# A change to a kernel

A Trainium2 kernel in Tile. Each change is traced through the code before it is run; then its result is given, and at the end why.

## The inputs

From the reference program:

~~~python
D_MODEL = 1024
BATCH = 1
SEQ = 1024
DEPTH = 2
GRID_W = 64
CTX_LEN = 256
N_MIXERS = 4
Q_BLOCK = 128
ROPE_BASE = 10000.0
EPS = 1e-6
NEG_INF = -1e30
GQA_HEADS = 16
GQA_KV_HEADS = 4
GQA_HEAD_DIM = 64
MLA_HEADS = 16
MLA_NOPE_DIM = 64
MLA_ROPE_DIM = 32
MLA_V_DIM = 64
MLA_Q_LORA = 384
MLA_KV_LORA = 256
DIFF_HEADS = 8
DIFF_HEAD_DIM = 64
NA_HEADS = 16
NA_HEAD_DIM = 64
NA_ROWS = 8
NA_COLS = 16
NA_QROWS = Q_BLOCK // GRID_W
FFN_DIM = 2816
kernel_name = 'hybrid_prefix_dit_trunk'
_drawn_inputs = setup_inputs
def setup_inputs(seed: int = 0) -> dict:
    key = jax.random.key(seed)
    ks = iter(jax.random.split(key, 32))
    D = D_MODEL
    def nrm(shape, scale=1.0):
        return jax.random.normal(next(ks), shape, jnp.float32) * scale
    def gain(shape):
        return 1.0 + nrm(shape, 0.02)
    la, lb, lc, ld = (len(range(m, DEPTH, N_MIXERS)) for m in range(N_MIXERS))
    gqa_in = (GQA_HEADS + 2 * GQA_KV_HEADS) * GQA_HEAD_DIM
    mla_in = MLA_Q_LORA + MLA_KV_LORA + MLA_ROPE_DIM
    return {
        'x': nrm((BATCH, SEQ, D)),
        'c': nrm((BATCH, D)),
        'ctx': nrm((BATCH, CTX_LEN, D)),
        'c_ctx': nrm((D,)),
        'ada_w': nrm((DEPTH, D, 6 * D), 0.5 * D ** -0.5),
        'ada_b': nrm((DEPTH, 6 * D), 0.02),
        'norm1_g': gain((DEPTH, D)),
        'norm2_g': gain((DEPTH, D)),
        'ffn_w_up': nrm((DEPTH, D, 2 * FFN_DIM), D ** -0.5),
        'ffn_conv_w': nrm((DEPTH, 3, 2 * FFN_DIM), 3 ** -0.5),
        'ffn_conv_b': nrm((DEPTH, 2 * FFN_DIM), 0.02),
        'ffn_w_down': nrm((DEPTH, FFN_DIM, D), FFN_DIM ** -0.5),
        'gqa_w_in': nrm((la, D, gqa_in), D ** -0.5),
        'gqa_q_norm_g': gain((la, GQA_HEAD_DIM)),
        'gqa_k_norm_g': gain((la, GQA_HEAD_DIM)),
        'gqa_w_out': nrm((la, GQA_HEADS * GQA_HEAD_DIM, D), (GQA_HEADS * GQA_HEAD_DIM) ** -0.5),
        'mla_w_in': nrm((lb, D, mla_in), D ** -0.5),
        'mla_q_norm_g': gain((lb, MLA_Q_LORA)),
        'mla_kv_norm_g': gain((lb, MLA_KV_LORA)),
        'mla_w_uq': nrm((lb, MLA_Q_LORA, MLA_HEADS * (MLA_NOPE_DIM + MLA_ROPE_DIM)), MLA_Q_LORA ** -0.5),
        'mla_w_ukv': nrm((lb, MLA_KV_LORA, MLA_HEADS * (MLA_NOPE_DIM + MLA_V_DIM)), MLA_KV_LORA ** -0.5),
        'mla_w_out': nrm((lb, MLA_HEADS * MLA_V_DIM, D), (MLA_HEADS * MLA_V_DIM) ** -0.5),
        'diff_w_in': nrm((lc, D, 3 * D), D ** -0.5),
        'diff_lambda': nrm((lc, 4, DIFF_HEAD_DIM), 0.1),
        'diff_subln_g': gain((lc, 2 * DIFF_HEAD_DIM)),
        'diff_w_out': nrm((lc, D, D), D ** -0.5),
        'na_w_in': nrm((ld, D, 3 * D), D ** -0.5),
        'na_rpb': nrm((ld, NA_HEADS, 2 * NA_ROWS - 1, 2 * NA_COLS - 1), 0.05),
        'na_w_out': nrm((ld, D, D), D ** -0.5),
        'final_norm_g': gain((D,)),
    }
def setup_inputs(seed=0):
    import zlib
    import numpy as np
    out = dict(_drawn_inputs(seed))
    spreads = {}
    factors = {'ctx': 5.872,
     'norm1_g': 8.0,
     'norm2_g': 6.404,
     'ffn_conv_b': 6.96,
     'gqa_q_norm_g': 8.0,
     'gqa_k_norm_g': 8.0,
     'mla_q_norm_g': 8.0,
     'mla_kv_norm_g': 8.0,
     'final_norm_g': 2.922}
    for name, (base, spread) in spreads.items():
        noise = np.random.default_rng([zlib.crc32(name.encode()), seed]).standard_normal(out[name].shape)
        drawn = base * np.exp(spread * noise) if base else spread * noise
        out[name] = jnp.asarray(drawn.astype(out[name].dtype))
    for name, factor in factors.items():
        out[name] = (out[name] * factor).astype(out[name].dtype)
    return out
~~~

## The kernel

This version passes the check below. Parts that the changes do not touch are left out, as marked.

~~~python
import heapq
import numpy as np
from contextlib import ExitStack
import concourse.bass as bass
import concourse.tile as tile
from concourse import mybir
from concourse.masks import make_identity
F32 = mybir.dt.float32
F32R = mybir.dt.float32r
BF16 = mybir.dt.bfloat16
AF = mybir.ActivationFunctionType
ALU = mybir.AluOpType
# ... lines 13 to 15 left out
P = 128
D = 1024
NX = 1024
NC = 256
NT = NX + NC
DC = D // P
GRID_W = 64
EPS = 1e-6
MROW_WAIT = 2.5
TAIL_WAIT = 4.0
PO_WAIT = 0.3
# ... lines 27 to 32 stand in the diff
DOWN1 = 13.5
ADA0 = (0, 3)
ADAP = 6.0
ADA1P = 12.0
PACE1 = 0.9
PIN = ("act", "dve", "pool")
PINB = ()
CTXW = 4.0
SILW = 3.5
PAIRS = (4,)
FFN = 2816
FC = FFN // P
ROPE_BASE = 10000.0
XB = [(0, 512, 0), (512, 1024, 0)]
CB = [(1024, 1280, 1)]
SPLIT = ((0, NX), (NX, NT))
# ... lines 49 to 56 left out
class Wide:
    def __init__(self, x, c):
        self.x, self.c = x, c
    def __getitem__(self, idx):
# ... lines 61 to 63 left out
        a, b = cols.start or 0, NT if cols.stop is None else cols.stop
# ... lines 65 to 68 left out
class Emitter:
# ... lines 70 to 74 left out
    def spawn(self, gen, delay=0.0):
        self.n += 1
        heapq.heappush(self.q, (self.now + delay, self.n, gen))
        self._run()
# ... lines 79 to 102 left out
def build(ctx, tc, A, out):
    nc = tc.nc
    class Engine:
        def __init__(self, name, eng):
            self.name, self.eng = name, eng
        def __getattr__(self, op):
            fn = getattr(self.eng, op)
# ... lines 110 to 115 left out
    em = Emitter()
    cp = ctx.enter_context(tc.tile_pool(name="const", bufs=1))
    wp = ctx.enter_context(tc.tile_pool(name="weights", bufs=3))
    bp = ctx.enter_context(tc.tile_pool(name="blocks", bufs=30))
    sp = ctx.enter_context(tc.tile_pool(name="small", bufs=3))
    ps = ctx.enter_context(tc.tile_pool(name="psum", bufs=2, space=PSUM))
    dr = ctx.enter_context(tc.tile_pool(name="dram", bufs=1, space=DRAM))
# ... lines 123 to 140 left out
    def pp(dt=F32):
        return bp.tile([P, 1024], dt, tag="pp", name=nm("pp"), bufs=4)
    def s2(dt=F32):
        return bp.tile([P, 512], dt, tag="s2", name=nm("s2"), bufs=4)
    def pD():
        return ps.tile([P, 1024], F32, tag="D", name=nm("psD"), bufs=2)
# ... lines 147 to 150 left out
    def load(dst, src):
        return tc.keep_in_program_order(nc.sync.dma_start(dst, src))
    def store(dst, src):
        nc.sync.dma_start(dst, src)
    def f(ap):
        return ap.bitcast(F32)
    def mm(o, l, r, start=True, stop=True, tp=None, more=False):
        n = r.shape[-1]
        if r.dtype == F32:
            c = max(4 * n, 4 * l.shape[-1]) / 2400.0 * (1.0 if tp is None else 0.5 if l.shape[-1] == 64 else 0.28)
        elif r.dtype == F32R:
# ... lines 162 to 195 left out
    order = [("w_in", 8, 1024), ("w_in", 9, 1024)]
# ... lines 197 to 239 left out
    def mm3(o, wh, wl, xh, xl, first=True, last=True, more=False):
        mm(o, wh, xh, first, False, more=more)
        mm(o, wh, xl, False, False, more=more)
        mm(o, wl, xh, False, last, more=more)
    def gemm(o, w, K, xh, xl, t0, t1, woff=0, wst=P, M=P, ks=None):
        wh, wl = w
# ... lines 246 to 249 left out
    def ada_group(i, g, pace):
# ... lines 251 to 258 left out
        acc = None
        for k in range(DC):
            raws, nxt = nxt, (fetch(k + 1) if pace == 0 and k + 1 < DC else None)
            yield pace
            acc = acc or pB()
# ... lines 264 to 280 left out
    def ada_slow(i, pace):
        for g in range(3):
            tot = blk()
            for k in range(0, DC, 2):
# ... lines 285 to 291 left out
                acc = pB()
# ... lines 293 to 314 left out
    class Norm:
# ... lines 316 to 325 left out
        def add(self, src, t0, t1, c=None):
            n = t1 - t0
            if t0 not in self.acc:
                self.acc[t0] = s2()
                act.activation(self.acc[t0][:, :n], src[:, t0:t1], AF.Square)
            else:
                sq = s2()
                act.activation(sq[:, :n], src[:, t0:t1], AF.Square)
                eng = pool if self.spread and self.cnt[t0] % 2 else dve
                eng.tensor_tensor(self.acc[t0][:, :n], self.acc[t0][:, :n], sq[:, :n], ALU.add)
            self.cnt[t0] += 1
        def finish(self, t0, t1, kind, wait=1.5):
            assert self.cnt[t0] == self.C
            n = t1 - t0
            nt = n // P
            acc = self.acc.pop(t0)
            yield wait
            ss = pB()
            for i in range(nt):
                mm(ss[:, i:i + 1], acc[:, i * P:(i + 1) * P], ones[:, 0:1])
            r = rstd(ss[:, :nt], nt, self.inv)
            bc = s4()
            dve.tensor_copy(bc[:, :n].rearrange("p (a b) -> p a b", b=P),
                            r[:, :nt].unsqueeze(2).to_broadcast([P, nt, P]))
            yield 1.8
            rb = pB()
            for i in range(nt):
                tr(rb[:, i * P:(i + 1) * P], bc[:, i * P:(i + 1) * P])
            yield 0.2
            before = self.order[:self.order.index(t0)]
            while not self.gate() or any(self.done[b] < self.C for b in before):
                yield 0.3
            for c in self.seq(t0):
                self.produce(c, t0, t1, kind, rb[:, :n])
                self.done[t0] += 1
                yield self.pace * n / 512
        def ready(self, t0, c=None):
            return self.done[t0] > (self.C - 1 if c is None else c)
    def modulated(src, i, which, blocks, w=NT):
# ... lines 365 to 367 left out
        def produce(c, t0, t1, kind, rb):
# ... lines 369 to 382 left out
            eng = dve if c % 2 else pool
            eng.tensor_tensor(hl[c][:, t0:t1], t[:, :n], f(hh[c][:, t0:t1]), ALU.subtract)
        return Norm(DC, 1.0 / D, blocks, produce), hh, hl
    def halves(norm_src, i, which, blocks):
        src = norm_src
        full = len(blocks) == 3
        st = {}
        H = dict(hh=[None] * DC, hl=[None] * DC, T=[None] * 4)
        gh, gl = [], []
        tt, tu = [None] * 4, [None] * 4
        def cut(hi, lo, t, eng):
            act.copy(hi, t)
            eng.tensor_tensor(lo, t, f(hi), ALU.subtract)
# ... lines 396 to 434 left out
        norm = Norm(DC, 1.0 / D, blocks, produce)
        norm.order = [0, NX, 512] if full else [0, 512]
        norm.seq = lambda t0: (0, 4, 1, 5, 2, 6, 3, 7) if t0 == 512 else range(DC)
        return norm, H
    def proj_ps(full=True):
# ... lines 440 to 442 left out
        if full:
            bl.append((b[:, 0:256], NX, NT))
        return d, b, bl
    def first_tiles(norm, keys, hh, hl, blocks, full, done):
        wts = [weight(*k) for k in keys]
        pss = [proj_ps(full) for _ in keys]
        for bi, (t0, t1, _) in enumerate(blocks):
            for k in range(DC):
                em.until(lambda: norm.ready(t0, k))
# ... lines 452 to 455 left out
    def unit_max(u, pace):
        nq, full = u["nq"], u["full"]
# ... lines 458 to 461 left out
        for h in range(2):
            kap = u["ak"][h]
            for qp in range(0, nqt, 2):
                bc = pB()
                for dq in range(2):
                    qap = u["aq"][h][:, (qp + dq) * P:(qp + dq + 1) * P]
                    mm(bc[:, dq * 256:(dq + 1) * 256], qap, kap[:, NX:NT])
                dst = mx[:, h * nqt + qp:h * nqt + qp + 2, 2] if full else m[:, h * nqt + qp:h * nqt + qp + 2]
                dve.reduce_max(dst, bc.rearrange("p (a b) -> p a b", a=2), axis=AX.X)
                yield pace
                if full:
                    for dq in range(2):
                        qap = u["aq"][h][:, (qp + dq) * P:(qp + dq + 1) * P]
                        for j in range(2):
                            b = pB()
                            mm(b, qap, kap[:, j * 512:(j + 1) * 512])
                            dve.reduce_max(mx[:, h * nqt + qp + dq, j:j + 1], b, axis=AX.X)
                            yield pace
        if full:
            dve.reduce_max(m, mx, axis=AX.X)
# ... lines 482 to 484 left out
        dve.scalar_tensor_tensor(mb[:, :w, 1], m[:, :w], -1.0, mb[:, :w, 0], ALU.mult, ALU.subtract)
# ... lines 486 to 490 left out
        for h in range(2):
            act.copy(u["mrow"][h], pr[32 * h:32 * h + 2, :nq])
# ... lines 493 to 499 left out
    def weigh(u, po, pt, kc, first, last):
        nq = u["nq"]
        for h in range(2):
            mm(po[64 * h:64 * h + 64, :nq], u["v"](h, kc), pt[:, h * nq:(h + 1) * nq], first, last, tp=(0, 64 * h))
    def tail(u, po, acc, wait):
# ... lines 505 to 507 left out
        act.copy(o[:, :nq], po[:, :nq])
        yield wait
        pss = pB()
        for h in range(2):
            mm(pss[64 * h:64 * h + 64, :nq], ones, acc[:, h * nq:(h + 1) * nq], tp=(0, 64 * h))
# ... lines 513 to 519 left out
    def ctx_unit(make, scale):
# ... lines 521 to 527 left out
        for kc in (8, 9):
            S = pB()
            scores(u, S, kc)
            pt = pp()
            act.activation(pt[:, :2 * nq], S[:, :2 * nq], AF.Exp, scale=scale)
            pts.append(pt)
# ... lines 534 to 539 left out
    class Attention:
        def __init__(self, makes, scale, pace):
            self.makes, self.scale, self.pace = makes, scale, pace
            self.n = len(makes)
            self.units = [dict() for _ in makes]
        def prep(self, i):
            while i and "prepped" not in self.units[i - 1]:
                yield 0.5
            yield from self.makes[i](self.units[i])
            self.units[i]["prepped"] = True
        def maxima(self):
            for u in self.units:
# ... lines 552 to 554 left out
        def start(self, prep):
            self.units[0]["wait"] = MROW0
            em.spawn(self.prep(0) if prep else self.maxima())
        def run(self, extra=None):
            em.spawn(self.prep(1))
            pend = None
            def flush():
                u, po, pt, i, last = pend
                weigh(u, po, pt, i, i == 0, last)
                if i == 0:
                    u["p0"] = pt
                elif i == 1:
                    u["acc"] = s4()
                    pool.tensor_tensor(u["acc"], u.pop("p0"), pt, ALU.add)
                elif i in PAIRS:
                    u["pair"] = pt
# ... lines 571 to 577 stand in the diff
                em.until(lambda: "ready" in u)
                if i + 2 < self.n:
                    em.spawn(self.prep(i + 2), 1.0)
                if extra:
                    extra(i)
                po = None
                for k in range(10):
                    S = pD()
                    scores(u, S, k)
                    pt = pp()
                    act.activation(pt, S, AF.Exp, scale=self.scale)
                    if pend is not None:
                        flush()
                    po = po if po is not None else pB()
                    pend = (u, po, pt, k, k == 9)
            flush()
    def out_proj(i, wname, oh, ol, xsrc, blocks, norm, w, avail, xs, spill=None, ahead=None):
        full = w == NT
        gx = []
        def evac(oc, bi, d, b):
            t0, t1, kind = blocks[bi]
            o = d[:, t0:t1] if t0 < NX else b[:, 0:256]
            x = xs[oc]
            dve.scalar_tensor_tensor(x[:, t0:t1], o, ADA[i][:, 16 + oc, kind:kind + 1], x[:, t0:t1],
                                     ALU.mult, ALU.add)
            norm.add(x, t0, t1)
            if spill is not None:
                em.spawn(keep(oc, t0, t1))
        def keep(oc, t0, t1):
            yield 2.0
            if spill[oc] is None:
                spill[oc] = dr.tile([P, w], F32, name=f"xr{i}_{oc}")
            store(spill[oc][:, t0:t1], xs[oc][:, t0:t1])
        for pair in range(4):
            ocs = (2 * pair, 2 * pair + 1)
            wts, pss = [], []
            if pair == 3 and ahead:
                em.spawn(ahead(), 1.0)
            for oc in ocs:
                xs[oc] = wide(gx, F32, full)
                load(xs[oc][:, :NX], xsrc[oc][:, :NX])
                if full:
                    load(xs[oc][:, NX:], xsrc[oc][:, NX:])
# ... lines 621 to 623 left out
            if pair == 0:
                for k0, k1 in ((0, DC - 1), (DC - 1, DC)):
                    for j in range(2):
                        for bi, (t0, t1, _) in enumerate(blocks):
# ... lines 628 to 630 left out
                            if k1 == DC:
                                evac(ocs[j], bi, *pss[j][:2])
            elif pair < 3:
                for j in range(2):
                    for bi, (t0, t1, _) in enumerate(blocks):
                        gemm(pss[j][2][bi][0], wts[j], DC, oh, ol, t0, t1)
                        evac(ocs[j], bi, *pss[j][:2])
            else:
                for t0 in norm.order:
                    bi = [b[0] for b in blocks].index(t0)
                    t0, t1, kind = blocks[bi]
                    for j in range(2):
                        gemm(pss[j][2][bi][0], wts[j], DC, oh, ol, t0, t1)
                        evac(ocs[j], bi, *pss[j][:2])
                    em.spawn(norm.finish(t0, t1, kind))
    def ffn(i, xs, norm, hh, hl, blocks, w, after, side=None):
        full = w == NT
# ... lines 648 to 654 left out
        def gate(c, part, u, gh, gl):
# ... lines 656 to 659 left out
            act.copy(gh, u[0])
            yield 1.0
            pool.tensor_tensor(gl, u[0], f(gh), ALU.subtract)
# ... lines 663 to 674 left out
        def down_evac(oc, o, t0, t1, kind):
            x = xs[oc][:, t0:t1]
            dve.scalar_tensor_tensor(x, o, ADA[i][:, 40 + oc, kind:kind + 1], x, ALU.mult, ALU.add)
        def down_block(c, wt, oc, t0, t1, kind):
            o = pB()[:, :t1 - t0]
            gh, gl = gs[c][t0 // NX]
            b0, b1 = t0 % NX, t0 % NX + t1 - t0
            a = slice(oc * P, (oc + 1) * P)
            mm3(o, wt[0][:, a], wt[1][:, a], gh[:, b0:b1], gl[:, b0:b1])
# ... lines 684 to 688 left out
        for c in range(FC):
# ... lines 690 to 696 left out
            if c == 0:
# ... lines 698 to 700 left out
                for t0, t1, kind in blocks:
                    outs = [ds[t][:, t0:t1] if t0 < NX else cps[:, t * 256:(t + 1) * 256] for t in range(2)]
                    for k, t in ([(k, t) for k in range(DC) for t in range(2)] if t0 < NX else
                                 [(k, t) for t in range(2) for k in range(DC)]):
                        em.until(lambda: norm.ready(t0, k))
# ... lines 706 to 741 left out
        after.spread = True
        wd = weight(f"w_dn{i}", c)
        em.until(lambda: len(gs[c]) == (2 if full else 1))
        for t0, t1, kind in blocks:
# ... lines 746 to 751 left out
    def lohalf(t):
        return f(t[:, 512:1024])
    def cut(t, src, eng):
        act.copy(t[:, 0:512], src)
        eng.tensor_tensor(t[:, 512:1024], src, f(t[:, 0:512]), ALU.subtract)
    class Up:
        PR = dict(P1=("A11", "B11"), P2=("A12", "B21"), P3=("S4", "B22"), P4=("A22", "T4"), P5=("S1", "T1"),
                  P6=("S2", "T2"), P7=("S3", "T3"), Q1=("A21", "B11"), Q2=("A22", "B21"),
                  V1=("A11", 0), V2=("A12", 4), G1=("A21", 0), G2=("A22", 4))
        def __init__(self, i, norm, H, full):
# ... lines 762 to 765 left out
            self.gscr = [dr.tile([P, 3584], F32, name=f"g{i}_{p}") for p in range(FC // 2)]
            self.cscr = [dr.tile([P, NC], F32, name=f"gc{i}_{c}") for c in range(FC)] if full else None
        def load(self, c, j):
            if c >= FC:
                return
            o, w, t = self.ops[c], self.w, "rb" if j else "ra"
            o[t] = pp() if j else wtile("wraw", F32)
            load(o[t][:, 0:512], w[c][:, j * 512:j * 512 + 512])
            load(o[t][:, 512:1024], w[FC + c][:, j * 512:j * 512 + 512])
# ... lines 775 to 778 left out
        def sums(self, c):
            a11, a12, a21, a22 = (self.quad(c, n) for n in ("A11", "A12", "A21", "A22"))
            dve.tensor_tensor(a22, a21, a22, ALU.add)
            dve.tensor_tensor(a21, a11, a21, ALU.subtract)
            dve.tensor_tensor(a11, a22, a11, ALU.subtract)
            dve.tensor_tensor(a12, a12, a11, ALU.subtract)
        def split(self, c, n, eng=None):
# ... lines 786 to 793 left out
        def mov(self, name, k):
            H = self.H
# ... lines 796 to 806 left out
        def step(self, c, n, k):
            s = self.st[c]
            wn, xn = self.PR[n]
            w = self.ops[c][wn]
            wh, wl = w[:, k * P:(k + 1) * P], w[:, 512 + k * P:512 + (k + 1) * P]
# ... lines 812 to 827 left out
            more = n in ("P6", "P7", "P4", "P3")
# ... lines 829 to 874 left out
        def conv(self, c, which):
# ... lines 876 to 890 left out
            scr = self.gscr[c // 2]
            g0, g1 = self.st[c - 1].pop("oval"), s.pop("oval")
            dve.tensor_tensor(x[:, 512:1024], g1[:, 512:1024], g0[:, 512:1024], ALU.subtract)
            dve.tensor_tensor(g0[:, 512:1024], g0[:, 512:1024], g0[:, 0:512], ALU.subtract)
            dve.tensor_tensor(x[:, 0:512], g1[:, 512:1024], g0[:, 512:1024], ALU.subtract)
# ... lines 896 to 901 left out
            dve.tensor_tensor(g1[:, 0:512], g1[:, 0:512], x[:, 0:512], ALU.subtract)
            yield 1.0
            store(scr[:, 3072:3584], g1[:, 0:512])
        def ahead(self):
            self.load(0, 0)
            self.load(0, 1)
# ... lines 908 to 914 left out
        def run(self, tail):
            em.until(lambda: "go" in self.ops[0])
            ctx = self.full
            seq = [[(0, "P1")], [(0, "P2")], [(0, "Q1")], [(0, "Q2")]]
            seq += ctx * [[(0, "V1")], [(0, "V2")], [(0, "G1")], [(0, "G2")]]
            seq += [[(1, "P1")]] + ctx * [[(1, "V1")]] + [[(0, "P6"), (0, "P5")], [(0, "P7")], [(0, "P3")]]
            for c in range(1, FC + 1):
                if c > 1 and c < FC:
                    seq += [[(c, "P1")]] + ctx * [[(c, "V1")]]
                if c > 1:
                    seq += [[(c - 1, "P3")]] + ctx * [[(c - 1, "G1")]] + [[(c - 1, "P4")]] + ctx * [[(c - 1, "G2")]]
                if c < FC:
                    seq += [[(c, "P6")], [(c, "P5")], [(c, "P2")]] + ctx * [[(c, "V2")]] + [[(c, "P7")]]
            late = None
            for g in seq:
                if g[0] == (2, "P1"):
                    pinned.update(PIN)
                self.before(*g[0])
                if g[0] == (FC - 1, "P7" if ctx else "P1"):
                    em.spawn(tail())
                for k in range(4):
                    for c, n in g:
                        self.step(c, n, k)
                if late:
                    self.after(*late)
                    late = None
                for c, n in g:
                    if n == "P1" and ctx and c:
                        late = c, n
                    else:
                        self.after(c, n)
        def before(self, c, n):
            sp = self.split
            if c == 0:
                if n == "P1":
                    sp(0, "A21")
                    self.sums(0)
                elif n == "P2":
                    sp(0, "S2")
                    sp(0, "S1")
                elif n == ("V2" if self.full else "Q1"):
                    sp(0, "S3")
                    sp(0, "S4")
                    self.load(1, 0)
                    self.load(1, 1)
                elif n == ("G2" if self.full else "Q2"):
                    sp(1, "A11")
                elif n == "P6":
# ... lines 963 to 966 left out
                    self.sums(1)
                elif n == "P7":
                    sp(1, "S2")
                elif n == "P3":
                    sp(1, "S1")
                return
            if n == "P1" and c > 1:
# ... lines 974 to 977 left out
            elif n == "P3" and c + 1 < FC:
                self.sums(c + 1)
                sp(c + 1, "S2")
            elif n == "P4" and c + 1 < FC:
                sp(c + 1, "S1")
            elif n == "P6":
                sp(c, "S3")
                self.load(c + 1, 0)
            elif n == "P2":
                sp(c, "S4")
                self.load(c + 1, 1)
            elif n == "P7":
                sp(c + 1, "A11")
    class Down:
        ORDER = (("P1", "A11", 0), ("P2", "A12", 1024), ("P4", "A22", 3072), ("P5", "S1", 512), ("P6", "S2", 2048),
                 ("P7", "S3", 2560), ("P3", "S4", 1536))
        NP = FC // 2
        def __init__(self, i, up, xr, xs, after):
            self.i, self.up, self.xr, self.xs, self.norm = i, up, xr, xs, after
            self.w = A[f"w_dn{i}"]
# ... lines 998 to 1004 stand in the diff
        def raw(self, p, j, half):
            if self.R[p][j] is None:
                self.R[p][j] = wtile("wraw", F32) if self.full and p + j == 0 else blk()
            load(self.R[p][j][:, half * 512:half * 512 + 512], self.w[2 * p + j][:, half * 512:half * 512 + 512])
# ... lines 1009 to 1015 stand in the diff
                    load(f(t[:, 256:512]), self.up.cscr[p])
                    if p >= 4 and p < 12:
                        k = p % 4
                        if k == 0:
                            self.xc = s4()
                        self.xs[p - 4] = Wide(self.xs[p - 4], self.xc[:, k * 256:k * 256 + 256])
# ... lines 1022 to 1032 stand in the diff
                    load(self.xs[oc], self.xr[oc][:, 0:NX])
                self.fetched += 1
# ... lines 1035 to 1041 stand in the diff
                        cut(t, r[:, j * 512:j * 512 + 512], (pool, dve)[j])
                    g = self.gop[q, p]
                    act.copy(g[:, 0:256], f(g[:, 256:512]))
# ... lines 1045 to 1051 stand in the diff
                    a11, a21, a12, a22 = (r[:, a:a + 512] for r in (r0, r1) for a in (0, 512))
                    dve.tensor_tensor(a22, a21, a22, ALU.add)
# ... lines 1054 to 1063 stand in the diff
            yield 8.0
            self.cuts(1)
        def run(self, hook=None):
            pinned.clear()
            pinned.update(PINB)
            X = Y = None
            for s, (q, p) in enumerate(self.steps):
                if hook and (q, p) == (6, 5):
# ... lines 1072 to 1104 stand in the diff
                for h in range(2):
                    mm3(Z[j][:, h * 256:h * 256 + 256], w[h][:, j * P:(j + 1) * P],
                        w[h][:, 512 + j * P:512 + (j + 1) * P], g[:, 0:256], g[:, 256:512], c == 0 and h == 0,
                        c == FC - 1, True)
                if c == FC - 1:
                    for h in range(2):
                        oc = j + 4 * h
                        x = self.xs[oc][:, NX:NT]
# ... lines 1113 to 1125 stand in the diff
    xs = [wide(gx) for _ in range(DC)]
    hh, hl = [None] * DC, [None] * DC
    modA = cp.tile([P, DC, 2], F32, name="modA01")
    def fetch_x(t0, t1):
        for c in range(DC):
            load(xs[c][:, t0:t1], A["xT"][c * P:(c + 1) * P, t0:t1])
    def squares(t0, t1):
        n = t1 - t0
        acc = s2()
        for c in range(DC):
            sq = s2() if c else acc
            act.activation(sq[:, :n], xs[c][:, t0:t1], AF.Square)
            if c:
                dve.tensor_tensor(acc[:, :n], acc[:, :n], sq[:, :n], ALU.add)
        return acc
    def spread(acc, t0, t1):
# ... lines 1142 to 1144 left out
        for i in range(nt):
            mm(ss[:, i:i + 1], acc[:, i * P:(i + 1) * P], ones[:, 0:1])
        r = rstd(ss[:, :nt], nt, 1.0 / D)
# ... lines 1148 to 1153 left out
    def scaled(rb, t0, t1, *cs):
        for c in cs:
            dve.tensor_tensor(xs[c][:, t0:t1], rb, xs[c][:, t0:t1], ALU.mult)
    def shifted(c, t0, t1, kind):
# ... lines 1158 to 1160 left out
        act.activation(hh[c][:, t0:t1], xs[c][:, t0:t1], AF.Identity, scale=sa, bias=sb)
        pool.tensor_scalar(t[:, :n], xs[c][:, t0:t1], sa, sb, ALU.mult, ALU.add)
        dve.tensor_tensor(hl[c][:, t0:t1], t[:, :n], f(hh[c][:, t0:t1]), ALU.subtract)
    halfs = {}
    def fetch_a(h, *ks):
        for k in ks:
            r = s4()
            load(r.rearrange("p (a b) -> p a b", a=2),
# ... lines 1169 to 1179 left out
    def ada_half(h):
        sb = s2()
        act.copy(sb, halfs.pop(h))
# ... lines 1183 to 1209 left out
    wts = [ws["parts"].pop(j) for j in range(2)]
# ... lines 1211 to 1216 left out
        t0, t1, _ = ALLB[bi]
# ... lines 1218 to 1222 left out
    acc = squares(512, NX)
# ... lines 1224 to 1227 left out
    rb = spread(acc, 512, NX)
# ... lines 1229 to 1233 left out
    fetch_x(NX, NT)
# ... lines 1235 to 1242 left out
    acc = squares(NX, NT)
# ... lines 1244 to 1248 left out
    load(cos0, A["cs0"][0])
    load(sin0, A["cs0"][1])
    for c in range(4, DC):
        shifted(c, 512, NX, 0)
    rb = spread(acc, NX, NT)
    scaled(rb, NX, NT, *range(DC))
    first(1, 4, 5, 6, 7)
    for c in range(DC):
        shifted(c, NX, NT, 1)
# ... lines 1258 to 1283 left out
        for t0, t1 in ((0, 512), (512, 1024), (1024, 1280)):
# ... lines 1285 to 1315 left out
        for t0, t1 in SPLIT:
# ... lines 1317 to 1319 left out
        for t0, t1 in SPLIT:
# ... lines 1321 to 1323 left out
    def unit0(c, t0, t1):
        def make(u):
# ... lines 1326 to 1334 left out
            if t0 < NX:
                q = s2()[:, :nq]
                ta, tb = s4(F32R), s4(F32R)
                a1, a2, b1, b2 = ta[:, :nq], ta[:, nq:], tb[:, :nq], tb[:, nq:]
            else:
                q = blk()[:, :nq]
                t = blk(F32R)
                a1, a2, b1, b2 = (t[:, x * nq:(x + 1) * nq] for x in range(4))
# ... lines 1343 to 1362 left out
    def ctx_side(i):
        if i == 0:
            em.spawn(ada_slow(1, ADA1P))
        if i % 2 == 1:
            c = i // 2
            def run():
                yield from ctx_unit(unit0(c, NX, NT), 0.125)
                cdone[c] = True
# ... lines 1371 to 1375 left out
    def values():
        wv = [weight("w_v", j) for j in range(2)]
        for tp in range(5):
            b = pB()
            for t in (2 * tp, 2 * tp + 1):
                o = b[:, (t % 2) * 256:(t % 2) * 256 + 256]
                for k in range(DC):
                    wh, wl = wv[k // 4]
# ... lines 1384 to 1395 left out
        for o, t0, t1 in bl:
# ... lines 1397 to 1400 left out
        for prep, at in ((True, PREP0), (False, START0)):
# ... lines 1402 to 1406 left out
    units = att.units
    xs = [None] * DC
    def avail0(k):
        return "done" in units[2 * k] and "done" in units[2 * k + 1] and k in cdone
    norm, H = halves(xs, 0, 2, ALLB)
    xr = [None] * DC
    up = Up(0, norm, H, True)
    out_proj(0, "w_out0", oh, ol, [A["xT"][c * P:(c + 1) * P, :] for c in range(DC)], ALLB, norm, NT, avail0, xs,
             xr, up.ahead)
    xs = [None] * DC
    norm1, hh1, hl1 = modulated(xs, 1, 1, ALLB)
    norm1.order = [0, NX, 512]
# ... lines 1419 to 1424 left out
    norm, hh, hl = norm1, hh1, hl1
# ... lines 1426 to 1436 left out
    def gained(C, inv, gname, blocks, w):
# ... lines 1438 to 1440 left out
        def produce(c, t0, t1, kind, rb):
# ... lines 1442 to 1445 left out
            eng = pool if c % 2 else dve
# ... lines 1447 to 1455 left out
        for t0, t1, kind in ALLB:
# ... lines 1457 to 1461 left out
    def rope_tile():
        wt = weight("m_rope", None)
        d, b, bl = proj_ps()
        for o, t0, t1 in bl:
            gemm(o[0:32], wt, DC, hh, hl, t0, t1, wst=32, M=32)
        k = wide(gkv)
        act.copy(k[0:32, :NX], d[0:32])
        act.copy(k[0:32, NX:], b[0:32, :256])
        kr.append(k)
    first_tiles(norm, [("m_in", 3), ("m_in", 4)], hh, hl, ALLB, True, kv_done)
    for j in range(3):
# ... lines 1473 to 1475 left out
        for t0, t1, kind in XB:
            gemm(d[:, t0:t1], wt, DC, hh, hl, t0, t1)
            act.copy(cq[j][:, t0:t1], d[:, t0:t1])
            cqn.add(cq[j], t0, t1)
            if j == 2:
                em.spawn(cqn.finish(t0, t1, kind, 1.5))
# ... lines 1482 to 1487 left out
    def key_rope():
# ... lines 1489 to 1500 left out
        for t0, t1 in SPLIT:
            act.copy(krh[0:32, t0:t1], kr[0:32, t0:t1])
        yield 2.5
        for j in range(NK):
            for t0, t1 in SPLIT:
                act.copy(KH[j][64:96, t0:t1], kr[0:32, t0:t1])
                pool.tensor_tensor(KL[j][64:96, t0:t1], kr[0:32, t0:t1], f(krh[0:32, t0:t1]), ALU.subtract)
# ... lines 1508 to 1510 left out
    def quad_prep(Q):
# ... lines 1512 to 1514 left out
        for tp in range(5):
            b = pB()
            for t in (2 * tp, 2 * tp + 1):
                ts = slice(t * P, (t + 1) * P)
                for k in range(2):
                    sl = slice(k * 256, k * 256 + 256)
                    mm3(b[:, (t % 2) * 256:(t % 2) * 256 + 256], kvh[k][:, ts], kvl[k][:, ts],
                        wt[0][:, sl], wt[1][:, sl], k == 0, k == 1)
            for j in range(2):
                act.copy(vs[j][:, tp * 256:tp * 256 + 256].rearrange("p (t e) -> p t e", t=2),
# ... lines 1525 to 1529 left out
        for t in range(2):
# ... lines 1531 to 1533 left out
            act.copy(qr[:, s], d)
# ... lines 1535 to 1542 left out
            act.copy(rh[:, s], qr[:, s])
        state["v"], state["qr"], state["rh"] = vs, qr, rh
    def pair_prep(p):
# ... lines 1546 to 1548 left out
        for t0, t1, kind in ALLB:
# ... lines 1550 to 1552 left out
            for h in range(2):
                s = (2 * p + h) % NK
                src = b[64 * h:64 * h + 64, :n]
                act.copy(KH[s][0:64, t0:t1], src)
                dve.tensor_tensor(KL[s][0:64, t0:t1], src, f(KH[s][0:64, t0:t1]), ALU.subtract)
# ... lines 1558 to 1561 left out
    def unit1(p, t0, t1):
        def make(u):
# ... lines 1564 to 1569 left out
            for h in range(2):
# ... lines 1571 to 1574 left out
                act.copy(qh[0:64], d[r, :])
                act.copy(qh[64:96], f(rh[j:j + 32, t0:t1]))
                dve.tensor_tensor(ql[0:64], d[r, :], f(qh[0:64]), ALU.subtract)
                pool.tensor_tensor(ql[64:96], qr[j:j + 32, t0:t1], f(rh[j:j + 32, t0:t1]), ALU.subtract)
# ... lines 1579 to 1582 left out
                mrow.append(qh[96:98])
                yield 1.0
            def out_cb(o):
                store(oscr[p][:, t0:t1], o)
            u.update(nq=t1 - t0, full=True, ak=ak, aq=aq, mrow=mrow, passes=passes,
                     v=lambda h, kc: v[:, kc * P + 64 * h:kc * P + 64 * h + 64], out=out_cb)
        return make
    em.spawn(key_rope())
    em.until(lambda: "rope" in state and all(kvn.ready(t0) for t0, _, _ in ALLB) and
             all(cqn.ready(t0) for t0, _, _ in XB))
# ... lines 1593 to 1599 stand in the diff
        for c in range(8):
            while not ("done" in units[2 * c] and "done" in units[2 * c + 1]):
                yield 0.5
            o = s4()
            load(o, oscr[c])
            a, l = blk(F32R), blk(F32R)
            act.copy(a, o)
            eng = pool if c % 3 == 2 else dve
# ... lines 1608 to 1614 stand in the diff
    up = Up(1, norm, H, False)
    out_proj(1, "w_out1", oh, ol, xscr, XB, norm, NX, lambda k: ol[k] is not None, xs, xr, up.ahead)
    outs = {}
    class Final(Norm):
        def add(self, src, t0, t1, c):
            super().add(src, t0, t1)
            act.activation(src[:, t0:t1], src[:, t0:t1], AF.Copy, scale=pcol("fin", c))
    def final(c, t0, t1, kind, rb):
        x = xo[c][:, t0:t1]
        if c % 3 == 2:
            if t0 not in outs:
                outs[t0] = s4()
                act.copy(outs[t0][:, :t1 - t0], rb)
            pool.tensor_tensor(x, x, outs[t0][:, :t1 - t0], ALU.mult)
# ... lines 1629 to 1635 stand in the diff
    up.run(down.ahead)
    down.run()
    em.drain()
def _wtiles(w, K):
    M = w.shape[1] // P
    return np.ascontiguousarray(w.reshape(K, P, M, P).transpose(2, 1, 0, 3).reshape(M, P, K * P))
def _cols(v):
    return v.reshape(-1, P).T
def _rope_angles(rot_dim):
    t = np.arange(NX)
# ... lines 1646 to 1651 left out
def _arrays(i):
# ... lines 1653 to 1664 left out
    for l in range(2):
        A[f"w_up{l}"] = _wtiles(i["ffn_w_up"][l], DC)
        A[f"w_dn{l}"] = np.ascontiguousarray(i["ffn_w_down"][l].reshape(FC, P, D))
# ... lines 1668 to 1679 left out
    parts = [_cols(i["norm1_g"][0]), _cols(i["norm1_g"][1]), _cols(i["norm2_g"][0]), _cols(i["norm2_g"][1]),
# ... lines 1681 to 1684 left out
    A["par"] = np.ascontiguousarray(np.concatenate(parts, axis=1))
# ... lines 1686 to 1702 left out
def kernel(**inputs):
# ... lines 1704 to 1710 left out
    out = nc.dram_tensor("out", (D, NX), F32, kind="ExternalOutput").ap()
# ... lines 1712 to 1715 left out
~~~

## The check

Each version is built for the chip and then run in the instruction-level simulator with its race detector on. The run must end, and the outputs must be finite and agree with the reference within bounds. A version can fail by a data race, a semaphore race, a deadlock, NaN or inf, wrong values, a read of memory that it has not written, or a refusal by the build. The simulator fills memory that was never written with NaN and refuses most reads of bytes that still belong to an earlier tile. Tile gives a tile its slot at its first write; tiles of one tag take their slots in the order in which the code first writes them, while other ready work may be reordered; a deadlock over slots is found when the kernel is built.

## Change 1, to the kernel above

~~~diff
--- before.py
+++ after.py
@@ -27,6 +27,9 @@
 PACE0 = 0.75
 START0 = 5
 VAT = 8
+ADDW = 0.7
+FETCHO = 14
+LASTDVE = (6, 7, 8, 9)
 PREP0 = 5
 MROW0 = 8.0
 ADABLK = False
@@ -571,7 +574,8 @@
                 else:
                     if "pair" in u:
                         dve.tensor_tensor(pt, pt, u.pop("pair"), ALU.add)
-                    pool.tensor_tensor(u["acc"], u["acc"], pt, ALU.add)
+                    eng = dve if u is self.units[-1] and i in LASTDVE else pool
+                    eng.tensor_tensor(u["acc"], u["acc"], pt, ALU.add)
                 if last:
                     em.spawn(tail(u, po, u["acc"], TAIL_WAIT))
             for i, u in enumerate(self.units):
@@ -998,7 +1002,8 @@
             self.R = [[None, None] for _ in range(self.NP)]
             self.wop, self.gop = {}, {}
             self.full = up.full
-            self.steps = [(n, p) for n in range(7) for p in range(self.NP)]
+            self.order = self.ORDER if self.full else self.ORDER[:6] + (("P3a", "S4", 1536), ("P3b", "S4", 1792))
+            self.steps = [(n, p) for n in range(len(self.order)) for p in range(self.NP)]
             if self.full:
                 self.steps[3 * self.NP:3 * self.NP] = [(7, c) for c in range(FC)]
             self.fetched = self.cutted = 0
@@ -1009,7 +1014,7 @@
         def fetch(self, n):
             while self.fetched < min(n, len(self.steps)):
                 q, p = self.steps[self.fetched]
-                if q == 7:
+                if q == 7 and self.full:
                     if p % 2 == 0:
                         self.raw(p // 2, 0, 1)
                     t = self.gop[q, p] = s2(F32R)
@@ -1022,11 +1027,12 @@
                         load(self.xs[p - 4][:, NX:NT], self.xr[p - 4][:, NX:NT])
                     self.fetched += 1
                     continue
-                name, wn, off = self.ORDER[q]
+                name, wn, off = self.order[q]
+                n = 256 if name[2:] else 512
                 if name in ("P1", "P2", "P4") or name == "P5" and not self.full:
                     self.raw(p, *dict(P1=(0, 0), P2=(1, 0), P4=(1, 1), P5=(0, 1))[name])
                 t = self.gop[q, p] = pp(F32R)
-                load(lohalf(t), self.up.gscr[p][:, off:off + 512])
+                load(f(t[:, n:2 * n]), self.up.gscr[p][:, off:off + n])
                 if 4 <= p < 8 and q < 2:
                     oc = 4 * q + p - 4
                     self.xs[oc] = blk()
@@ -1035,7 +1041,7 @@
         def cuts(self, n):
             while self.cutted < min(n, len(self.steps)):
                 q, p = self.steps[self.cutted]
-                if q == 7:
+                if q == 7 and self.full:
                     r = self.R[p // 2][p % 2]
                     self.wop[q, p] = ts = wtile("whi"), wtile("wlo")
                     for j, t in enumerate(ts):
@@ -1045,7 +1051,7 @@
                     dve.tensor_tensor(g[:, 256:512], f(g[:, 256:512]), f(g[:, 0:256]), ALU.subtract)
                     self.cutted += 1
                     continue
-                name, wn, off = self.ORDER[q]
+                name, wn, off = self.order[q]
                 r0, r1 = self.R[p]
                 t = self.wop[q, p] = wtile(("whi", "wlo")[self.cutted % 2])
                 if name == "P5":
@@ -1054,10 +1060,12 @@
                     dve.tensor_tensor(a21, a11, a21, ALU.subtract)
                     dve.tensor_tensor(a11, a22, a11, ALU.subtract)
                     dve.tensor_tensor(a12, a12, a11, ALU.subtract)
-                j, a = dict(P1=(0, 0), P2=(1, 0), P4=(1, 512), P5=(1, 512), P6=(0, 0), P7=(0, 512), P3=(1, 0))[name]
-                cut(t, self.R[p][j][:, a:a + 512], pool)
+                j, a = dict(P1=(0, 0), P2=(1, 0), P4=(1, 512), P5=(1, 512), P6=(0, 0), P7=(0, 512), P3=(1, 0))[name[:2]]
+                cut(t, self.R[p][j][:, a:a + 512], dve if name == "P3b" and p % 2 else pool)
                 g = self.gop[q, p]
-                cut(g, lohalf(g), dve)
+                n = 256 if name[2:] else 512
+                act.copy(g[:, 0:n], f(g[:, n:2 * n]))
+                dve.tensor_tensor(g[:, n:2 * n], f(g[:, n:2 * n]), f(g[:, 0:n]), ALU.subtract)
                 self.cutted += 1
         def ahead(self):
             self.fetch(2)
@@ -1072,33 +1080,63 @@
                     hook()
                 self.fetch(s + 1 + 3)
                 self.cuts(s + 1 + 2)
-                if q == 7:
+                if q == 7 and self.full:
                     if p == 0:
                         d = [pD(), pD()]
                         Z = [d[j // 2][:, (j % 2) * 512:(j % 2) * 512 + 512] for j in range(4)]
                     self.context(p, Z)
                     continue
-                name = self.ORDER[q][0]
+                name = self.order[q][0]
+                halved = not self.full and name[:2] in ("P5", "P3")
                 if p == 0:
                     if name == "P1":
                         Y = [pB() for _ in range(4)]
                     elif name in ("P2", "P4", "P5"):
                         d = [pD(), pD()]
                         X = [d[j // 2][:, (j % 2) * 512:(j % 2) * 512 + 512] for j in range(4)]
-                bank = Y if name in ("P1", "P6", "P7") else X
                 w, g = self.wop.pop((q, p)), self.gop.pop((q, p))
-                more = name in ("P6", "P7", "P3")
+                more = name[:2] in ("P6", "P7", "P3")
+                last = p == self.NP - 1
                 for j in range(4):
-                    mm3(bank[j], w[:, j * P:(j + 1) * P], w[:, 512 + j * P:512 + (j + 1) * P], g[:, 0:512],
-                        g[:, 512:1024], p == 0 and not more, p == self.NP - 1, more)
-                    if p == self.NP - 1:
-                        self.evac(name, j, bank[j])
-                if p == self.NP - 1 and name in ("P7", "P3"):
-                    t0 = 0 if name == "P7" else 512
-                    em.spawn(self.norm.finish(t0, t0 + 512, 0))
-                    if self.full and t0 == 0:
-                        em.spawn(self.norm.finish(NX, NT, 1))
+                    wh, wl = w[:, j * P:(j + 1) * P], w[:, 512 + j * P:512 + (j + 1) * P]
+                    if halved:
+                        for h in {"P5": (0, 1), "P3a": (0,), "P3b": (1,)}[name]:
+                            o = d[h][:, j * 256:j * 256 + 256]
+                            a, n = (h * 256, 512) if name == "P5" else (0, 256)
+                            mm3(o, wh, wl, g[:, a:a + 256], g[:, n + a:n + a + 256],
+                                name == "P5" and p == 0 and j % 2 == 0, last, True)
+                            if last:
+                                self.evac(name[:2], j, o, 512 + h * 256, 256)
+                    else:
+                        bank = Y if name in ("P1", "P6", "P7") else X
+                        mm3(bank[j], wh, wl, g[:, 0:512], g[:, 512:1024], p == 0 and not more, last, more)
+                        if last:
+                            self.evac(name, j, bank[j])
+                if last and name in ("P2", "P7", "P3", "P3a", "P3b"):
+                    em.spawn(self.sums(name))
             pinned.clear()
+        def sums(self, name):
+            N = self.norm
+            for j in range(4):
+                for oc, t0, n in self.parts(name, j):
+                    for b0, b1 in ((t0, t0 + n),) if self.full or n == 256 or t0 == 0 else ((512, 768), (768, 1024)):
+                        N.add(self.xs[oc], b0, b1, oc)
+                    if name == "P7":
+                        yield ADDW
+            if name == "P7":
+                em.spawn(N.finish(0, 512, 0))
+                if self.full:
+                    em.spawn(N.finish(NX, NT, 1))
+            elif name == "P3":
+                em.spawn(N.finish(512, 1024, 0))
+            elif name in ("P3a", "P3b"):
+                t0 = 512 if name == "P3a" else 768
+                em.spawn(N.finish(t0, t0 + 256, 0))
+            yield 0.0
+        def parts(self, name, j):
+            if name in ("P3a", "P3b"):
+                return [(j, 512 if name == "P3a" else 768, 256)]
+            return dict(P2=[(j, 0, 512)], P7=[(j + 4, 0, 512), (j + 4, 512, 512)], P3=[(j, 512, 512)])[name]
         def context(self, c, Z):
             w, g = self.wop.pop((7, c)), self.gop.pop((7, c))
             for j in range(4):
@@ -1113,13 +1151,12 @@
                         dve.scalar_tensor_tensor(x, Z[j][:, h * 256:h * 256 + 256],
                                                  ADA[self.i][:, 40 + oc, 1:2], x, ALU.mult, ALU.add)
                         self.norm.add(self.xs[oc], NX, NT, oc)
-        def evac(self, name, j, o):
+        def evac(self, name, j, o, at=None, n=512):
             for oc, t0 in dict(P1=[(j, 0)], P2=[(j, 0)], P4=[(j + 4, 0)], P5=[(j + 4, 512)], P6=[(j, 512)],
                                P7=[(j + 4, 0), (j + 4, 512)], P3=[(j, 512)])[name]:
-                x = self.xs[oc][:, t0:t0 + 512]
+                t0 = t0 if at is None else at
+                x = self.xs[oc][:, t0:t0 + n]
                 dve.scalar_tensor_tensor(x, o, ADA[self.i][:, 40 + oc, 0:1], x, ALU.mult, ALU.add)
-                if name in ("P2", "P7", "P3"):
-                    self.norm.add(self.xs[oc], t0, t0 + 512, oc)
     ALLB = XB + CB
     ALLQ = [(NX, NT, 1)]
     gx = []
@@ -1593,7 +1630,6 @@
     att1 = Attention([unit1(p, t0, t1) for p in range(8) for t0, t1, _ in XB], 96.0 ** -0.5, PACE1)
     att1.start(True)
     att1.start(False)
-    att1.run()
     units = att1.units
     oh, ol = [None] * 8, [None] * 8
     def fetch_o():
@@ -1608,7 +1644,7 @@
             eng.tensor_tensor(l, o, f(a), ALU.subtract)
             oh[c], ol[c] = a, l
             yield 0.5
-    em.spawn(fetch_o())
+    att1.run(lambda i: em.spawn(fetch_o()) if i == FETCHO else None)
     xs = [None] * DC
     norm, H = halves(xs, 1, 2, XB)
     xr = [None] * DC
@@ -1629,7 +1665,7 @@
         else:
             dve.tensor_tensor(x, rb, x, ALU.mult)
         store(out[c * P:(c + 1) * P, t0:t1], x)
-    fnorm = Final(DC, 1.0 / D, XB, final)
+    fnorm = Final(DC, 1.0 / D, [(0, 512, 0), (512, 768, 0), (768, 1024, 0)], final)
     fnorm.pace = 0.3
     xo = [None] * DC
     down = Down(1, up, xr, xo, fnorm)
~~~

### Trace

1. Hunks in order.
 - Constants `ADDW`, `FETCHO`, `LASTDVE`.
 - `flush`: the last attention unit's `acc` adds move from pool to dve for i in 6..9.
 - `Down.__init__`: `self.order`; the non-full version has 8 entries, so 88 steps. The full version has 77 + 22 = 99.
 - `fetch`: guard on `q == 7`, and a new local `n` that sizes the gscr load (tag pp).
 - `cuts`: the same guard, `name[:2]`, cut engine choice, and a local `n` that sizes the split of `g`.
 - `run`: P5/P3 in 256-column halves over `d[0]`, `d[1]` (tag D, two banks each).
 - `sums`, `parts`: squares move out of `evac` (tag s2).
 - `evac`: `at`, `n`.
 - `att1.run` gets a hook that spawns `fetch_o` at unit 14.
 - `fnorm` gets three blocks.

2. `LASTDVE`. `acc` and `pt` are SBUF F32 tiles, legal on dve. `acc` was written by pool at i = 1. The pool-to-dve handover is a tile dependency, which Tile turns into a semaphore. At i = 4, `PAIRS` stores the pair; i = 5 adds it to `pt`; 6 to 9 read only `acc` and `pt`. Closed.

3. PSUM halves for the non-full P5. `o = d[h][:, j * 256:j * 256 + 256]` is 1 KiB, so j = 0, 1 share bank 0 of `d[h]` and j = 2, 3 share bank 1. Does j = 1 add onto stale data? The start flag is `name == "P5" and p == 0 and j % 2 == 0`. The Trainium skill's PSUM page says the first start clears the bits of the whole 2 KiB bank, and a matmul without it overwrites where the bit is clear. At p = 0, j = 0 clears and writes columns 0..255; j = 1 finds clear bits in 256..511 and overwrites; j = 2 clears the other bank. At p = 1 no start is issued, so sums build up. P3a adds to `d[0]` and P3b to `d[1]`, after P5's evacuation. The values agree.

4. Operand slices. P5: hi `g[:, a:a+256]` with a = 0 or 256, lo `g[:, 512+a:...]`. P3a: hi 0..255, lo 256..511, matching the load into `f(t[:, 256:512])`. gscr offsets 1536 and 1792 with 256 columns each cover the former 1536..2047. In bounds.

5. `parts` and the norm counts. P2 gives xs 0..3 at block 0; P7 gives xs 4..7 at block 0 and at 512 (split into 512 and 768 when not full); P3a/P3b give 0..3 at 512 and 768. Each block reaches 8 = C. For the full version, P3 supplies the four at 512. Counts close.

6. `fetch(self, n)`. Does the new local collide with the argument? The loop header is `while self.fetched < min(n, len(self.steps)):` and its body now runs `n = 256 if name[2:] else 512`. The header is evaluated again on every trip, with the overwritten `n`.
 - Layer 0, `ahead` calls `self.fetch(2)`. Trip 1: fetched = 0 < min(2, 99); name "P1", n = 512; fetched becomes 1.
 - Trip 2: 1 < min(512, 99) = 99.
 - Trip 3, which should not happen: 2 < 99. A middle trip at q = 7 takes `continue` without touching n, still 512.
 - Last: fetched = 99. A single call emits all 99 fetches. In layer 1, n is 512 or 256, both above 88, so all 88 go out.

7. `cuts(self, n)` has the same header and the same assignment `n = 256 if name[2:] else 512`. `self.cuts(1)` therefore cuts every step.

8. What do the extra fetches claim? Each of the 77 non-context steps makes `t = self.gop[q, p] = pp(F32R)`; tag pp has `bufs=4`. Context steps make 22 tiles of tag s2, with 4 slots. `raw` makes 21 blk tiles besides one wraw, and xs takes 8 more: 29 of 30 blk slots, at one point of the code. The fifth pp tile gets a slot only when the first is released, after the matmuls of down step (0, 0). Those are legal later in the code, so the question is whether they can run first.

9. `ahead` is the `tail` spawned inside `up.run` at `g[0] == (FC - 1, "P7" if ctx else "P1")`, before the last group steps. Still to be written in the code are up's P7, P3, G1, P4 and G2 of c = 21, their evacuations, and `conv`. Tiles of one tag are first written in code order, so any such up tile of tag pp, blk or s2 now stands behind all of down's tiles of that tag.
 - Down's later pp tiles need down's matmuls. Those write `Y = [pB() ...]` and `pD()` (D has 2 slots), whose first writes follow up's remaining PSUM tiles.
 - Up's PSUM tiles are released by evacuations, which need working tiles behind down's.
 That is a cycle if those evacuations use one of these tags. The allocating lines of `after` and `conv` are left out, but `oval` values span 1024 columns and are held until the pair is complete.

10. A second link points the same way. `load(f(t[:, n:2 * n]), self.up.gscr[p][:, off:off + n])` for p = 10 is now traced before `conv` of c = 21 does `store(scr[:, 3072:3584], g1[:, 0:512])`. The load cannot depend on that later store; instead the store must wait for the read. Likewise `cscr[21]` is read ahead of its writer. If the schedule could get through, these reads would take DRAM bytes that were never written. In the version before, two fetches touched only gscr[0] and gscr[1], long finished.

11. Moved `fetch_o`: it is spawned at unit 14 and polls `"done" in units[...]`, while `oh`, `ol`, `units` exist before `att1.run`. The names are bound in time, and `out_proj` waits on `ol[k] is not None`. Harmless.

12. Ranking. The shadowed `n` is certain on every schedule: the two-step prefetch becomes a whole-phase prefetch into four slots, ahead of up's own last tiles. The slot cycle is found while building, before the simulator could meet the unwritten DRAM reads of step 10. The forecast is a deadlock over slots; the lesser alternative is a read of unwritten memory.

Verdict before the run: it deadlocks (chance of passing: 3 in 100).

### Result

The version deadlocked.

~~~text
DeadlockException: Deadlock detected!
Tile pp_1967_11683 (needed by I-11684, InstDMACopy from kernel.py::155) is waiting for a slot of tag 'pp' of pool 'blocks' (bufs=4); all of that tag's slots are held by pp_1957_11637, pp_1961_11671, pp_1963_11675, pp_1965_11679.
If the tiles on a line above must be live at the same time, raise bufs= for their tag or give some of them another tag.
  line 1748, in kernel: with tile.TileContext(nc) as tc, ExitStack() as ctx:
~~~

## Trying a fix

Steps 6 to 8 found it: the reused `n` turns `fetch(2)` into a whole-phase prefetch. The message shows it: `pp_1967_11683`, first written by DMA 11684 from `load`, waits while four `pp` tiles fill `bufs=4`. Both `fetch` and `cuts` need a separate width name.

~~~diff
--- before.py
+++ after.py
@@ -1029,9 +1029,9 @@
                     continue
                 name, wn, off = self.order[q]
-                n = 256 if name[2:] else 512
+                span = 256 if name[2:] else 512
                 if name in ("P1", "P2", "P4") or name == "P5" and not self.full:
                     self.raw(p, *dict(P1=(0, 0), P2=(1, 0), P4=(1, 1), P5=(0, 1))[name])
                 t = self.gop[q, p] = pp(F32R)
-                load(f(t[:, n:2 * n]), self.up.gscr[p][:, off:off + n])
+                load(f(t[:, span:2 * span]), self.up.gscr[p][:, off:off + span])
                 if 4 <= p < 8 and q < 2:
                     oc = 4 * q + p - 4
@@ -1064,7 +1064,7 @@
                 cut(t, self.R[p][j][:, a:a + 512], dve if name == "P3b" and p % 2 else pool)
                 g = self.gop[q, p]
-                n = 256 if name[2:] else 512
-                act.copy(g[:, 0:n], f(g[:, n:2 * n]))
-                dve.tensor_tensor(g[:, n:2 * n], f(g[:, n:2 * n]), f(g[:, 0:n]), ALU.subtract)
+                span = 256 if name[2:] else 512
+                act.copy(g[:, 0:span], f(g[:, span:2 * span]))
+                dve.tensor_tensor(g[:, span:2 * span], f(g[:, span:2 * span]), f(g[:, 0:span]), ALU.subtract)
                 self.cutted += 1
         def ahead(self):
~~~

With `span` holding the width, `fetch(2)` stops at two steps, `cuts(1)` at one, and `run` keeps its windows of three and two steps ahead. The same columns are loaded and split, and no tile is added. What remains is a fault hidden until now: three open `s2` accumulators plus a square fill exactly four slots in the last norm, and the earlier `fetch_o` claims `blk` tiles during attention. Neither appears cyclic, so a pass is likely. Chance of passing: 86 in 100.

The patched version passed the check.

The run confirms that separate width names remove the deadlock and that the slot use which the try calls "a fault hidden until now" is no fault under this check; the patched version was not run on a chip. The patch cures the fault and gives up no part of the change. `cuts` was mended in the same run, so its hunk is not proven alone. "The message shows it" says too much: the message shows full slots, while the prefetch follows from the code.

## Why change 1 failed

A bound that a `while` header reads must keep its meaning throughout the body, because the header is evaluated again on every trip; a value of another meaning must not be put in its name. The rule comes from the code: `min(n, len(self.steps))` bounds both `fetch` and `cuts`. Before the change the widths were the fixed 512 of `lohalf` and of `off:off + 512`, so nothing in either loop assigned `n`. One call of `fetch` then asks for many `pp` tiles before the code has written the `down` steps that use and release them. The exact closing edge of the slot cycle is not named.

On a chip. The build stops while the instructions are being ordered, so no program exists and nothing reaches a chip.

The trace in hindsight. The forecast was right. Step 6 decided it, by evaluating the header again after the first trip; its bounds of 99 and 88 hold. Step 8 spoke of "the fifth pp tile"; the gap from 1957 to 1961 suggests that one holder may not come from this run of fetches, so the blocked tile is possibly down's fourth. Step 9 left its cycle conditional, since allocations in `after` and `conv` are left out; the message settles the tag but not the whole cycle. Step 10's early reads of `gscr[10]` and `cscr[21]` never came to a run; in the patched version `fetch(2)` again touches only `gscr[0]` and `gscr[1]`.

To carry over. When a change adds a local size inside a loop, check that its name is not one that the `while` header reads again, and count how many tiles a prefetch call then takes from its tag.
